# A change to a kernel

A Trainium2 kernel in raw Bass. Each change is traced through the code before it is run; then its result is given, and at the end why.

## The inputs

From the reference program:

~~~python
D_MODEL = 2048
BATCH = 1
SEQ = 256
DEPTH = 1
HEAD_DIM = 128
N_HEADS_DIFF = 6
N_HEADS_MOBA = 4
N_HEADS_DIL = 6
N_SELF_HEADS = N_HEADS_DIFF + N_HEADS_MOBA + N_HEADS_DIL
W_DIFF = N_HEADS_DIFF * HEAD_DIM
W_MOBA = N_HEADS_MOBA * HEAD_DIM
W_DIL = N_HEADS_DIL * HEAD_DIM
MIX_WIDTH = W_DIFF + W_MOBA + W_DIL
DIFF_QK_DIM = HEAD_DIM // 2
Q_BLOCK = 128
MOBA_BLOCK = 256
MOBA_TOPK = 3
MOBA_Q_CHUNK = 64
DIL_PAIRS = ((128, 1), (512, 4), (2048, 16))
DIL_BLOCK = 128
N_BUCKETS = 32
REL_MAX_DIST = 2048
N_MEM = 256
N_MEM_HEADS = 4
MEM_WIDTH = N_MEM_HEADS * HEAD_DIM
D_FF = 5632
CONV_WIDTH = 3
NORM_EPS = 1e-6
NEG_INF = -1e30
MIX_WIDTH_2 = D_MODEL
NSA_HEADS = 8
NSA_KV_HEADS = 2
HEAD_DIM_2 = MIX_WIDTH_2 // 2 // NSA_HEADS
NSA_WIDTH = NSA_HEADS * HEAD_DIM_2
GQA_GROUP = NSA_HEADS // NSA_KV_HEADS
KV_WIDTH = NSA_KV_HEADS * HEAD_DIM_2
ROPE_DIM = HEAD_DIM_2 // 4
ROPE_THETA = 500000.0
CMP_LEN = 32
CMP_STRIDE = 16
CMP_HIDDEN = 2 * HEAD_DIM_2
SEL_LEN = 64
def setup_inputs(seed=0):
    out = dict(first_inputs(seed))
    for name, value in second_inputs(seed + 1).items():
        if name != "x":
            out[name + "_2"] = value
    return out
def setup_inputs(seed=0):
    import zlib
    import numpy as np
    out = dict(_drawn_inputs(seed))
    spreads = {}
    factors = {'g_mix': 2.874,
     'diff_subln': 4.049,
     'g_cross': 8.0,
     'g_mem': 8.0,
     'g_ffn': 3.803,
     'conv_b': 8.0,
     'ff1_pre_g_2': 4.503,
     'ff1_post_g_2': 6.37,
     'mix_pre_g_2': 3.498,
     'mix_post_g_2': 13.6,
     'cmp_pos_k_2': 8.0,
     'nsa_gate_b_2': 50.085,
     'conv_b_2': 3.144,
     'rg_b_a_2': 54.164,
     'rg_b_i_2': 40.398,
     'attn_out_g_2': 27.918,
     'rec_out_g_2': 27.885,
     'ff2_pre_g_2': 22.925,
     'ff2_post_g_2': 37.391,
     'ple_pre_g_2': 34.612,
     'ple_post_g_2': 25.516,
     'cmp_pos_v_2': 6.571}
    for name, (base, spread) in spreads.items():
        noise = np.random.default_rng([zlib.crc32(name.encode()), seed]).standard_normal(out[name].shape)
        drawn = base * np.exp(spread * noise) if base else spread * noise
        out[name] = __import__('jax').numpy.asarray(drawn.astype(out[name].dtype))
    for name, factor in factors.items():
        out[name] = (out[name] * factor).astype(out[name].dtype)
    return out
~~~

## The kernel

This version passes the check below. Parts that the changes do not touch are left out, as marked.

~~~python
import math
from contextlib import ExitStack
import numpy as np
import concourse.bass as bass
from concourse import mybir
F32 = mybir.dt.float32
F32R = mybir.dt.float32r
I32 = mybir.dt.int32
ALU = mybir.AluOpType
ACT = mybir.ActivationFunctionType
AX_X = mybir.AxisListType.X
P = 128
T = 256
D = 2048
DC = D // P
FF = 5632
FC = FF // P
NB = 512
# ... lines 19 to 38 left out
PHASES = [("w_in", 5, 8), ("w_in_b", 7, 8), ("w_out", 4, 8), ("w_ckv", 2, 8), ("w_cq", 1, 8), ("w_co", 4, 2),
          ("up", 22, 8), ("down", 4, 22), ("ff1_up", 22, 8), ("ff1_down", 4, 22),
          ("in_c", 1, 8), ("nsa", 9, 0), ("wo_a", 4, 4), ("wo_r", 4, 4),
          ("ff2_up", 22, 8), ("ff2_down", 4, 22), ("ple_gate", 4, 8), ("ple_proj", 4, 1)]
PH = {}
_u = _c = 0
for _name, _cbs, _upc in PHASES:
    PH[_name] = dict(name=_name, u0=_u, c0=_c, cbs=_cbs, upc=_upc)
# ... lines 47 to 62 left out
def stage_units():
    late = [("w", e, 512 * cb, u) for e, cb in ((1, 3), (2, 4), (3, 1)) for u in range(8)]
    cmp = [("c", c, u) for c in (1, 0) for u in range(8)]
    rec = [("w", 5 + j, 2584 + 512 * j, (u + 4 * (j == 3)) % 8) for j in range(4) for u in range(8)]
# ... lines 67 to 70 left out
    return units + rec[:25] + [("r", 0), rec[25], ("r", 1)] + rec[26:]
# ... lines 72 to 76 left out
NSTART = [50, 54, 58, 62, 66, 70, 73, 77]
# ... lines 78 to 112 left out
class Chain:
# ... lines 114 to 118 left out
    def wait(self):
        self.eng.wait_ge(self.sem, self.n + self.reg)
    def __call__(self, ins):
        self.tick(ins)
        self.wait()
# ... lines 124 to 128 left out
def run_blocks(eng, ph, block, chain=None, per=0, peel=0):
# ... lines 130 to 144 left out
def program(nc, a, out):
    with ExitStack() as ctx:
# ... lines 147 to 152 left out
        for name, floats in (("raw", 4096), ("wh", 4096), ("wl", 4096), ("x", 4096), ("op", 8192),
                             ("h", FC * 512), ("vec", NVEC), ("t1", 1024), ("t2", 1024),
                             ("s", 2688), ("rstd", 256), ("rstd_mem", 256), ("ident", 128),
# ... lines 156 to 165 left out
        HR = sb("HR", "h", [P, FC, 2, T], F32R)
        HF = sb("HF", "h", [P, FC * 512])
        HFc = HF[:, :].rearrange("p (c t) -> p c t", t=T)
# ... lines 169 to 172 left out
        RSTD = sb("RSTD", "rstd", [P, T])
# ... lines 174 to 177 left out
        acc = ctx.enter_context(nc.psum_tensor("acc", [P, 8, 512], F32))
# ... lines 179 to 182 left out
        hi_done, lo_done, units_used = sem("hi_done"), sem("lo_done"), sem("units_used")
        t1_full, acc_free = sem("t1_full"), sem("acc_free")
# ... lines 185 to 192 left out
        var_ready, inv_ready, rstd_ready = sem("var_ready"), sem("inv_ready"), sem("rstd_ready")
# ... lines 194 to 227 left out
        def bank_of(g):
            return 4 * ((g + 1) % 2) if g < PH["in_c"]["c0"] else 4 * (g % 2)
        def t1_count(g):
            return g + 1 - (0 if g < 5 else 11 if g < 76 else 28)
        def stat_bank(ph):
            return (bank_of(ph["c0"]) + 4) % 8 + 3
# ... lines 234 to 237 left out
        def block_of(ph, c):
            return dict(u0=ph["u0"] + c * ph["upc"], upc=ph["upc"])
# ... lines 240 to 242 left out
        NORMS = ["mix", "mem", "cross", "ffn", "final", "ff1_pre", "ff1_post", "mix_pre",
                 "attn", "rec", "mix_post", "ff2_pre", "ff2_post", "ple_pre", "ple_post"]
        N = {n: i for i, n in enumerate(NORMS)}
# ... lines 246 to 249 left out
        SRC = {n: 4 * i for i, n in enumerate(["ffn", "final", "ff1_pre", "mix_pre", "ff2_pre",
# ... lines 251 to 270 left out
        maps_of = [[m for m, (pp, _) in enumerate(maps) if pp == p] for p in range(16)]
# ... lines 272 to 282 left out
        OF = 37
# ... lines 284 to 298 left out
        POSF, TURNS, RED = (HF[0:32, NP + T * k:NP + T * (k + 1)] for k in (1, 2, 3))
# ... lines 300 to 305 left out
        T1R = sb("T1R", "t1", [P, 4, T], F32R)
        T2R = sb("T2R", "t2", [P, 4, T], F32R)
        XCH = [(T1R if c < 4 else T2R)[:, c % 4, :] for c in range(8)]
        XCL = [HR[:, c // 2, c % 2, :] for c in XC_LO]
        XC = HFc[:, OF + 8:OF + 16, :]
# ... lines 311 to 317 left out
        def _(sp):
# ... lines 319 to 321 left out
            def load(u, more, src):
# ... lines 323 to 325 left out
                w = src.shape[-1]
                sp.dma_start(raw[:, s, :].rearrange("p (k n) -> p k n", n=w), src).then_inc(raw_full[s], 16)
            def stream(name, col, weight, rows=256, width=NB):
                ph = PH[name]
                def block(c, i):
                    for u in range(ph["upc"]):
# ... lines 332 to 334 left out
                        src = w[u * rows:(u + 1) * rows, bass.ds(first, width)]
                        load(ph["u0"] + c * ph["upc"] + u, i * (2 * ph["upc"]),
                             src.rearrange("(k p) n -> p k n", p=P))
# ... lines 338 to 344 left out
            for s in range(56):
                cb, r = LATE_COLS[s // 8], s % 8
                load(PH["w_in_b"]["u0"] + s, 0,
                     a["w_in"][256 * r:256 * r + 256, NB * cb:NB * cb + NB].rearrange("(k p) n -> p k n", p=P))
            for s, (c, r) in enumerate(OUT_UNITS):
                load(PH["w_out"]["u0"] + s, 0,
# ... lines 351 to 356 left out
            stream("ff1_up", *pairs(a["ff1_w_gate_2"], a["ff1_w_up_2"]))
            stream("ff1_down", *plain(a["ff1_w_down_2"]))
            stream("in_c", *plain(a["w_in_2"], 1024))
            for s, unit in enumerate(STAGE):
                if unit[0] == "w":
                    _, _, col, u = unit
                    src = a["w_in_2"][256 * u:256 * u + 256, col:col + NB].rearrange("(k p) n -> p k n", p=P)
                elif unit[0] == "c":
                    src = a[("cmp_k_w1_2", "cmp_v_w1_2")[unit[1]]][512 * unit[2]:512 * unit[2] + 512, :]\
                        .rearrange("(l p) n -> p l n", p=P)
                elif unit[0] == "g":
                    src = a["w_in_2"][1024 * unit[1]:1024 * unit[1] + 1024, 2560:2560 + P].rearrange("(k p) n -> p k n", p=P)
                else:
                    src = a[("rg_w_a_2", "rg_w_i_2")[unit[1]]].rearrange("h i j -> i h j")
                load(PH["nsa"]["u0"] + s, 0, src)
            for name, row in (("wo_a", 0), ("wo_r", 1024)):
                for n in range(16):
                    c, u = n // 4, n % 4
                    load(PH[name]["u0"] + n, 0,
                         a["w_out_2"][row + 256 * u:row + 256 * u + 256, NB * c:NB * c + NB]
                         .rearrange("(k p) n -> p k n", p=P))
            stream("ff2_up", *pairs(a["ff2_w_gate_2"], a["ff2_w_up_2"]))
            stream("ff2_down", *plain(a["ff2_w_down_2"]))
            stream("ple_gate", *plain(a["w_ple_gate_2"]))
            stream("ple_proj", *plain(a["w_ple_proj_2"]))
            for g in range(4):
                sp.wait_ge(out_done, g + 1)
                sp.dma_start(out.rearrange("(c p) t -> p c t", p=P)[:, 4 * g:4 * g + 4, :],
                             X[:, 4 * g:4 * g + 4, :]).then_inc(out_stored, 16)
# ... lines 386 to 396 stand in the diff
                width = 1024 // (8 if tiles == 1 else 2)
                chunks = 1024 // width
                def block(c, i):
                    g = ph["c0"] + c
                    if g == 1:
                        pe.wait_ge(rt_sb, 1)
                    if g >= 2:
                        pe.wait_ge(acc_free, i * 2 + (g - 1))
                    b = bank_of(g)
                    for u in range(ph["upc"]):
                        n = ph["u0"] + c * ph["upc"] + u
                        s = n % SLOTS
                        ready(u)
                        pe.wait_ge(lo_done, i * (2 * ph["upc"]) + (n + 1))
                        for k in range(chunks):
                            x = opr(chunks * u + k)
                            last = u == ph["upc"] - 1 and k == chunks - 1
# ... lines 414 to 424 left out
                        mm.then_inc(units_used, 1)
                    if norm and isinstance(i, int) and c == 0:
                        stat(norm, colsum, bank=stat_bank(ph))
# ... lines 428 to 436 left out
            def unit(n, g, ks, first, last):
# ... lines 438 to 448 left out
                mm.then_inc(units_used, 1)
# ... lines 450 to 505 left out
            for s in range(56):
                g, u = PH["w_in_b"]["c0"] + s // 8, s % 8
                if u == 0:
                    pe.wait_ge(acc_free, g - 1)
                unit(PH["w_in_b"]["u0"] + s, g, [OPR[:, 2 * u + k, :, :] for k in range(2)], u == 0, u == 7)
                attention(s)
            for s, (c, r) in enumerate(OUT_UNITS):
                g = PH["w_out"]["c0"] + c
                first, last = s in (0, 6, 16, 24), s in (13, 15, 23, 31)
                if first:
                    pe.wait_ge(acc_free, g - 1)
                pe.wait_ge(xs_lo, XS["attn1"] + (13 if r in (3, 4) else 9 if r >= 5 else 3))
                unit(PH["w_out"]["u0"] + s, g, [HR[:, OUT_AT[2 * r + k], :, :] for k in range(2)], first, last)
                attention(56 + s)
                if s == 25:
                    stat("mem", colsum)
            gemm("w_ckv", lambda k: OPR[:, k, :, :], lambda u: pe.wait_ge(xs_lo, XS["mem"] + 16))
            gemm("w_cq", lambda k: HR[:, k, :, :], lambda u: pe.wait_ge(xs_lo, XS["cross"] + 2 * (u + 1)))
            pe.wait_ge(acc_free, PH["w_cq"]["c0"])
            stat("cross", colsum, bank=stat_bank(PH["w_cq"]))
# ... lines 526 to 553 left out
                if h >= 2:
                    pe.wait_ge(xs_lo, XS["catt"] + h - 1)
                for kt in range(2):
                    mm = pe.matmul(acc[:, 4 + h % 2, 0:T], mv[:, h, kt, :], PTm[h % 2][:, kt * T:(kt + 1) * T],
                                   start=(kt == 0), stop=(kt == 1))
                mm.then_inc(m_o, 1)
            pe.wait_ge(m_vnat, 2)
            m_scores(0)
            for h in range(4):
                if h + 1 < 4:
                    m_scores(h + 1)
                m_turn(h)
                m_values(h)
            pe.wait_ge(xs_lo, XS["catt"] + 4)
            gemm("w_co", *from_op(XS["catt"]))
            def from_hidden(f):
                return (lambda k: HR[:, k, :, :]), (lambda u: pe.wait_ge(hid_lo, 11 * f + u // 2 + 1))
            gemm("up", *from_op(XS["ffn"]), norm="ffn")
            gemm("down", *from_hidden(0))
            stat("final", colsum)
            gemm("ff1_up", *from_op(XS["ff1"]), norm="ff1_pre")
            gemm("ff1_down", *from_hidden(1))
            stat("ff1_post", colsum)
            gemm("in_c", *from_op(XS["mixp"]), norm="mix_pre")
            n0, g0 = PH["nsa"]["u0"], PH["nsa"]["c0"]
            kTc = HF[:, NC:NC + 30]
            vcn = HF[0:NCMP, NC + 30:NC + 286].rearrange("p (g d) -> p g d", g=2)
            vsw = HF[:, NV:NV + 1024].rearrange("p (b g t d) -> p b g t d", b=2, g=2, t=2)
            swap = HF[0:32, OF * T:OF * T + 32]
            def gate_unit(n, g, u):
                s = n % SLOTS
                pe.wait_ge(lo_done, n + 1)
                for k in range(8):
                    x, first, last = OPR[:, 8 * u + k, :, :], u == 0 and k == 0, u == 1 and k == 7
                    w_hi, w_lo, dst = wh[:, s, k * P:(k + 1) * P], wl[:, s, k * P:(k + 1) * P], shared_tile(g, 0)
                    pe.matmul(dst, w_hi, x[:, 0, :], start=first, stop=False, skip_group_check=True)
                    pe.matmul(dst, w_hi, x[:, 1, :], start=False, stop=False, skip_group_check=True)
                    mm = pe.matmul(dst, w_lo, x[:, 0, :], start=False, stop=last, skip_group_check=True)
                mm.then_inc(units_used, 1)
            def cmp_unit(n, c, u):
                s = n % SLOTS
                if u == 0:
# ... lines 596 to 605 left out
                mm.then_inc(units_used, 1)
            def gate_pairs(n, r):
# ... lines 608 to 610 left out
                for j in range(4):
                    q = 4 * r + j
                    if q == 0:
                        pe.wait_ge(acc_free, g0 + 8)
# ... lines 615 to 626 left out
                mm.then_inc(units_used, 1)
# ... lines 628 to 669 left out
            def rope(step):
                if step in TURNS_OF_ROPE:
# ... lines 672 to 675 left out
                    else:
                        pe.wait_ge(acc_free, g0 + (0, 1, 1, 2, 3, 4, 4)[j])
# ... lines 678 to 688 left out
            def turn_values(b):
                if b == 0:
                    pe.wait_ge(rope_rd, 4)
                else:
                    pe.wait_ge(v_nat, 17)
                    pe.wait_ge(acc_free, g0 + 3)
# ... lines 695 to 720 left out
            for s, item in enumerate(STAGE):
                n = n0 + s
                if item[0] == "w":
                    _, e, _, u = item
                    first, last = u == (4 if e == 8 else 0), u == (3 if e == 8 else 7)
                    if first:
                        pe.wait_ge(acc_free, g0 + e - 1)
# ... lines 728 to 730 left out
                elif item[0] == "g":
                    if item[1] == 0:
                        pe.wait_ge(acc_free, g0 + 3)
# ... lines 734 to 737 left out
                if s in (25, 38):
                    turn_values((25, 38).index(s))
                compressed(s)
                if s == 50:
                    pe.wait_ge(c_kv, 1)
                    pe.wait_ge(gt_sig, 1)
                    for t in range(2):
                        mm = pe.transpose(acc[:, 7, 24 * t:24 * t + 24], HFc[0:24, ZG, t * P:(t + 1) * P],
                                          ident[0:24, 0:24])
                    mm.then_inc(gt_tp, 1)
                if s - 4 in NSTART:
                    n_values(NSTART.index(s - 4))
                if s - 3 in NSTART:
                    n_turn(NSTART.index(s - 3))
                if s in NSTART:
                    n_scores(NSTART.index(s))
            for n in range(16):
                c, u = n // 4, n % 4
                if u == 0:
                    pe.wait_ge(acc_free, PH["wo_a"]["c0"] + c - 1)
# ... lines 758 to 765 stand in the diff
                    pe.wait_ge(acc_free, PH["wo_r"]["c0"] + c - 1)
                pe.wait_ge(xs_lo, XS["nsa"] + 8 + 2 * u + 2)
# ... lines 768 to 774 stand in the diff
            stat("ff2_post", colsum)
            gemm("ple_gate", *from_op(XS["ple"]), norm="ple_pre")
            gemm("ple_proj", lambda k: HR[:, 8 + k, :, :], lambda u: pe.wait_ge(xs_lo, XS["p"] + 1))
            stat("ple_post", colsum)
        @block.scalar
        def _(act):
            act.dma_start(vec[:, :], a["vec"]).then_inc(vec_loaded, 16)
            act.dma_start(SM[0:24, 56:57], a["gate_b"]).then_inc(gb_loaded, 16)
            act.dma_start(ident[:, :], a["cst"][:, 0:P]).then_inc(cst_loaded, 16)
            act.dma_start(HF[0:32, 0:16], a["table"]).then_inc(tab_loaded, 16)
            act.dma_start(HF[0:32, 512:1024], a["onehot"]).then_inc(tab_loaded, 16)
            act.dma_start(HF[0:16, 1024:1536], a["diag"]).then_inc(tab_loaded, 16)
            act.dma_start(T2[:, 0, :], a["lam"].rearrange("a n -> (a n)").partition_broadcast(P))\
               .then_inc(lam_loaded, 16)
            def split(u, i, upc=0):
                s = u % SLOTS
                act.wait_ge(raw_full[s], i * (2 * upc * 16 // SLOTS) + 16 * (u // SLOTS + 1))
                if u >= SLOTS:
                    act.wait_ge(units_used, i * (2 * upc) + (u - SLOTS + 1))
                act.activation(wh[:, s, :], raw[:, s, :], ACT.Copy).then_inc(hi_done, 1)
            def splits(ph, c, i, first=0, end=None):
                for u in range(first, end or ph["upc"]):
                    n = ph["u0"] + c * ph["upc"] + u + LEAD
                    if n < UNITS:
                        split(n, i, ph["upc"])
            def take(ph, c, i, tiles=4, used=None):
                g = ph["c0"] + c
                if used is None:
                    act.wait_ge(units_used, i * (2 * ph["upc"]) + (ph["u0"] + (c + 1) * ph["upc"]))
                else:
                    act.wait_ge(units_used, used)
                if g >= 1:
                    act.wait_ge(acc_free, i * 2 + g)
                b = bank_of(g)
# ... lines 809 to 819 left out
            def std(name, dst=RSTD, factor=1.0):
                act.wait_ge(inv_ready, N[name] + 1)
                act.activation(dst[:, :], S[:, 2304:2304 + T], ACT.Sqrt, scale=factor * factor)\
                   .then_inc(rstd_ready, 1)
            def prep(src, gain, dst, norm=None, ph=None, sq=None):
                for c in range(DC):
                    if ph and c >= 6 and c % 2 == 0:
                        split(ph["u0"] + LEAD + c // 2 - 3, 0)
                    if norm == "cross" and c % 4 == 0:
                        act.wait_ge(acc_free, PH["w_out"]["c0"] + c // 4 + 1)
                    elif norm and c % 4 == 0:
                        act.wait_ge(ssq_src, SRC[norm] + c // 4 + 1)
                    act.activation(dst(c), src(c), ACT.Copy, scale=v(gain, c)).then_inc(xs_hi, 1)
                if ph:
                    for u in range(DC // 2 - 3, ph["upc"]):
                        split(ph["u0"] + LEAD + u, 0)
# ... lines 836 to 866 left out
            def q_rev(p):
# ... lines 868 to 870 left out
                elif p == 6:
                    act.wait_ge(acc_free, PH["w_in_b"]["c0"] + 5)
                elif p == 12:
                    act.wait_ge(acc_free, PH["w_in_b"]["c0"] + 7)
# ... lines 875 to 893 left out
            def o_hi(p):
                act.wait_ge(a_o, p + 1)
                src = acc[:, 7, 0:T][:, ::-1]
                h = HEADS[p]
                if h < 6:
                    act.activation(HFc[:, VC[h], :], src, ACT.Copy).then_inc(d_o, 1)
                else:
                    act.activation(HR[:, OUT_AT[h], 0, :], src, ACT.Copy).then_inc(xs_hi, 1)
            def attention(step):
# ... lines 903 to 917 left out
                for j in range(3):
# ... lines 919 to 922 left out
                    if step == 32 + 3 * j:
                        act.wait_ge(d_mix, j + 1)
                        act.activation(HR[:, 2 * j:2 * j + 2, 0, :], sq.rearrange("p (c t) -> p c t", t=T), ACT.Copy)\
# ... lines 926 to 929 left out
            for s in range(STEPS):
                split(PH["w_in_b"]["u0"] + s + LEAD, 0)
# ... lines 932 to 943 left out
            act.wait_ge(units_used, PH["w_ckv"]["u0"])
            prep(lambda c: X[:, c, :], "g_cross", lambda c: HR[:, c, 0, :], "cross", PH["w_ckv"], "cross")
# ... lines 946 to 971 left out
            def ff_up(name, f, conv, norm):
                ph = PH[name]
                def pair(j, i):
# ... lines 975 to 997 left out
                    act.activation(HR[:, bass.ds(i * 4 + 4 * j, 4), 0, :], T2[:, :, :], ACT.Copy).then_inc(hid_hi, 1)
# ... lines 999 to 1003 left out
            std("final")
            prep(lambda c: X[:, c, :], "ff1_pre_g_2", lambda c: OPR[:, c, 0, :], "ff1_pre", PH["ff1_up"], "ff1_pre")
            ff_up("ff1_up", 1, False, "ff1_pre")
            gemm("ff1_down")
            std("ff1_post", factor=0.5)
            prep(lambda c: X[:, c, :], "mix_pre_g_2", lambda c: OPR[:, c, 0, :], "mix_pre", PH["in_c"], "mix_pre")
            act.dma_start(HF[0:32, OF * T:OF * T + 33], a["cst"][0:32, CST_SWAP:CST_SWAP + 33]).then_inc(mask_loaded, 16)
            act.dma_start(HF[:, NT:NT + 444], a["cst"][:, CST_MASK:CST_MASK + 444]).then_inc(mask_loaded, 16)
            act.dma_start(POS[:, :], a["pos"].partition_broadcast(32)).then_inc(pos_loaded, 16)
            gemm("in_c", norm="mix_pre")
            n0, g0 = PH["nsa"]["u0"], PH["nsa"]["c0"]
# ... lines 1015 to 1032 left out
            def n_out(h):
                act.wait_ge(n_o, h + 1)
                act.activation(HFc[:, OF + h, :], acc[:, 6, 0:T], ACT.Copy).then_inc(n_of, 1)
            def gate_sigmoids(r, pairs):
                for j in pairs:
# ... lines 1038 to 1040 left out
                    else:
                        act.wait_ge(units_used, n0 + (76, 78)[r])
# ... lines 1043 to 1047 left out
            def attn_hi(c):
                act.wait_ge(n_of, c + 1)
                act.activation(OPR[:, 8 + c, 0, :], HFc[:, OF + c, :], ACT.Copy, scale=v("attn_out_g_2", c))\
                   .then_inc(xs_hi, 1)
            for s in range(84):
                if s in (75, 77):
                    gate_sigmoids((75, 77).index(s), (0, 1, 2))
# ... lines 1055 to 1071 left out
                if s in (26, 46):
                    c = 1 if s == 26 else 0
                    act.wait_ge(units_used, n0 + s + 1)
                    act.activation(CHID[c], acc[0:30, 4 + c, 0:T], ACT.Gelu_apprx_tanh).then_inc(c_gelu, 1)
                if s == 49:
                    act.wait_ge(gb_loaded, 16)
                    act.wait_ge(acc_free, g0 + 5)
                    act.activation(HFc[0:24, ZG, :], HFc[0:24, ZG, :], ACT.Sigmoid,
                                   bias=SM[0:24, 56:57]).then_inc(gt_sig, 1)
                if s - 4 in NSTART:
                    n_out(NSTART.index(s - 4))
                if s - 3 in NSTART:
                    n_copy(NSTART.index(s - 3))
                if s in NSTART:
                    n_exp(NSTART.index(s))
                if s in CONV0:
                    act.wait_ge(acc_free, g0 + (6 if s < 60 else 7))
                    for k in CONV0[s]:
                        act.activation(XC[:, k, :], HFc[:, ZX + k, :], ACT.Identity,
                                       scale=v("conv_w_2", 24 + k), bias=v("conv_b_2", k)).then_inc(r_c0, 1)
                if s - 1 in TAPS:
                    k = TAPS[s - 1]
                    act.wait_ge(r_xc, k + 1)
                    act.wait_ge(rope_done, 7)
                    act.activation(XCH[k], XC[:, k, :], ACT.Copy).then_inc(xc_hi, 1)
                if s in (75, 77):
                    gate_sigmoids((75, 77).index(s), (3,))
                if s >= 80:
                    act.wait_ge(units_used, n0 + 80)
                    attn_hi(2 * (s - 80))
                    attn_hi(2 * (s - 80) + 1)
            def rec_hi(c):
                act.activation(OPR[:, c, 0, :], XC[:, c, :], ACT.Copy, scale=v("rec_out_g_2", c)).then_inc(xs_hi, 1)
# ... lines 1105 to 1111 stand in the diff
                    act.wait_ge(units_used, n0 + 84)
                    act.activation(A_, LA, ACT.Exp).then_inc(r_a, 1)
                if n == 4:
                    act.wait_ge(r_ix, 1)
                    act.activation(XC, LA, ACT.Tanh, scale=-1.0).then_inc(r_a, 1)
                    act.wait_ge(r_a, 2)
                    act.activation(LA, LA, ACT.Exp, scale=2.0).then_inc(r_a, 1)
                if n == 6:
                    act.wait_ge(r_w, 1)
                    act.activation(XC, LA, ACT.Sqrt).then_inc(r_sw, 1)
                if n == 7:
                    zy = HFc[:, ZY:ZY + 8, :]
                    act.activation(zy, zy, ACT.Gelu_apprx_tanh).then_inc(r_gel, 1)
                if n >= 12:
                    if n == 12:
                        act.wait_ge(r_h, 1)
                    rec_hi(2 * (n - 12))
                    rec_hi(2 * (n - 12) + 1)
# ... lines 1130 to 1136 stand in the diff
            ff_up("ff2_up", 2, False, "ff2_pre")
            gemm("ff2_down")
            std("ff2_post", factor=0.5)
            prep(lambda c: X[:, c, :], "ple_pre_g_2", lambda c: OPR[:, c, 0, :], "ple_pre", PH["ple_gate"], "ple_pre")
            act.dma_start(HF[:, 12288:12800].rearrange("p (c t) -> p c t", t=T),
                          a["p"].rearrange("(c p) t -> p c t", p=P)).then_inc(p_loaded, 16)
            act.wait_ge(p_loaded, 16)
            act.activation(HR[:, 8:10, 0, :], HF[:, 12288:12800].rearrange("p (c t) -> p c t", t=T),
                           ACT.Copy).then_inc(xs_hi, 1)
            def gate_after(c, i):
                act.wait_ge(pg_pre, i * 2 + (c + 1))
                g = HFc[:, bass.ds(i * 8 + 4 * c, 4), :]
                act.activation(g, g, ACT.Sigmoid).then_inc(pg_sig, 1)
            gemm("ple_gate", gate_after, norm="ple_pre")
            gemm("ple_proj")
            std("ple_post")
        @block.vector
        def _(dve):
# ... lines 1155 to 1162 left out
            def splits(ph, c, i, first=0, end=None):
                for u in range(first, end or ph["upc"]):
                    n = ph["u0"] + c * ph["upc"] + u + LEAD
                    if n < UNITS:
                        split(n, i, ph["upc"])
            def collect(ph, c, i, dst, tiles=4):
                g = ph["c0"] + c
                dve.wait_ge(t1_full, i * 2 + t1_count(g))
                b = bank_of(g)
                dve.tensor_tensor(dst, acc[:, b:b + tiles, 0:T], T1[:, 0:tiles, :], ALU.add).then_inc(acc_free, 1)
            def collected(ph, c, i):
                dve.wait_ge(acc_free, i * 2 + (ph["c0"] + c + 1))
            def gemm(name, evac, norm=None):
                ph = PH[name]
                def block(c, i):
                    if norm and isinstance(i, int) and c == 0:
                        fold(norm)
                        rstd(norm, bank=stat_bank(ph))
# ... lines 1181 to 1184 left out
            def scaled(first, rstd, before, tiles=4, done=proj_out):
                def evac(ph, c, i):
# ... lines 1187 to 1189 left out
                    dve.tensor_tensor(HFc[:, bass.ds(i * 8 + (first + 4 * c), tiles), :], T2[:, 0:tiles, :],
                                      bc(rstd[:, :], tiles), ALU.mult).then_inc(done, 1)
# ... lines 1192 to 1203 left out
            def fold(name, last=None):
                if last is not None:
                    chain(dve.tensor_tensor(T2[:, :, :], last, last, ALU.mult))
                if name in POOLED:
                    dve.wait_ge(ssq_done, POOLED[name] + 1)
                if last is not None:
                    chain(dve.tensor_tensor(T2[:, :, :], T2[:, :, :], SSQ4, ALU.add))
                    chain(dve.tensor_tensor(S[:, 2048:2560].rearrange("p (c t) -> p c t", t=T), T2[:, 0:2, :],
                                            T2[:, 2:4, :], ALU.add))
                else:
                    chain(dve.tensor_tensor(S[:, 2048:2560], S[:, 0:512], S[:, 512:1024], ALU.add))
                dve.tensor_tensor(S[:, 1024:1280], S[:, 2048:2304], S[:, 2304:2560], ALU.add)\
                   .then_inc(colsum_ready, 1)
            def rstd(name, width=D, bank=7, wait=True):
                n = N[name]
                var = S[:, 2304:2304 + T]
                dve.wait_ge(stat_ready, n + 1)
                dve.tensor_scalar(var, acc[:, bank, 0:T], 1.0 / width, EPS, ALU.mult, ALU.add).then_inc(var_ready, 1)
                dve.wait_ge(var_ready, n + 1)
                dve.reciprocal(var, var).then_inc(inv_ready, 1)
                if wait:
                    dve.wait_ge(rstd_ready, n + 1)
# ... lines 1226 to 1229 left out
            def prep(first, src, gain, dst, ph=None, update=None, sq=None):
                for c in range(DC):
                    if ph and c >= 6 and c % 2 == 0:
                        split(ph["u0"] + LEAD + c // 2 - 3, 0)
# ... lines 1234 to 1236 left out
                    dve.scalar_tensor_tensor(dst[:, c, 1, :], src(c), v(gain, c), dst[:, c, 0, :].bitcast(F32),
                                             ALU.mult, ALU.subtract).then_inc(xs_lo, 1)
                if ph:
                    for u in range(DC // 2 - 3, ph["upc"]):
                        split(ph["u0"] + LEAD + u, 0)
# ... lines 1242 to 1247 left out
            def post_norm(y, first, gain, done, before=0):
                def update(g):
# ... lines 1250 to 1255 left out
                    chain.wait()
# ... lines 1257 to 1326 left out
            def o_lo(p):
                if p >= 6:
                    at = OUT_AT[HEADS[p]]
                    dve.wait_ge(xs_hi, XS["attn1"] + 3 + p - 5)
                    dve.tensor_tensor(HR[:, at, 1, :], acc[:, 7, 0:T][:, ::-1],
                                      HR[:, at, 0, :].bitcast(F32), ALU.subtract).then_inc(xs_lo, 1)
            def sub_norm(step):
                for j in range(3):
# ... lines 1335 to 1347 left out
                    if step == 33 + 3 * j:
                        dve.wait_ge(xs_hi, XS["attn1"] + j + 1)
                        dve.tensor_tensor(HR[:, 2 * j:2 * j + 2, 1, :], sq.rearrange("p (c t) -> p c t", t=T),
                                          HR[:, 2 * j:2 * j + 2, 0, :].bitcast(F32), ALU.subtract).then_inc(xs_lo, 1)
            def evac_in(e):
                g, cb = PH["w_in_b"]["c0"] + e, LATE_COLS[e]
                dve.wait_ge(units_used, PH["w_in_b"]["u0"] + 8 * e + 8)
                dve.tensor_tensor(HFc[:, 4 * cb:4 * cb + 4, :], shared_tiles(g), bc(RSTD[:, :], 4), ALU.mult)\
                   .then_inc(acc_free, 1)
            def evac_out(c, s):
                dve.wait_ge(units_used, PH["w_out"]["u0"] + s + 1)
                x = X[:, 4 * c:4 * c + 4, :]
                dve.tensor_tensor(x, shared_tiles(PH["w_out"]["c0"] + c), x, ALU.add).then_inc(acc_free, 1)
            for s in range(STEPS):
                if s < 56 and s % 8 == 7:
                    evac_in(s // 8)
                if s - 56 in (13, 15, 23, 31):
                    evac_out((13, 15, 23, 31).index(s - 56), s - 56)
# ... lines 1366 to 1371 left out
                split(PH["w_in_b"]["u0"] + s + LEAD, 0)
# ... lines 1373 to 1386 left out
                if s == 79:
                    fold("mem")
                if s == 81:
                    rstd("mem")
            prep(XS["cross"], lambda c: X[:, c, :], "g_cross", HR, PH["w_ckv"], sq="cross")
# ... lines 1392 to 1396 left out
            fold("cross")
            rstd("cross", bank=stat_bank(PH["w_cq"]))
# ... lines 1399 to 1426 left out
            def ff_up(name, f, conv, norm):
                ph = PH[name]
                def pair(j, i):
                    n = 11 * f + j + 1
                    if j == 0:
                        fold(norm)
                        rstd(norm, bank=stat_bank(ph))
# ... lines 1434 to 1438 left out
                    if conv:
# ... lines 1440 to 1447 left out
                        chain.wait()
# ... lines 1449 to 1459 left out
                    dve.tensor_tensor(HR[:, bass.ds(i * 4 + 4 * j, 4), 1, :], T2[:, :, :],
                                      HR[:, bass.ds(i * 4 + 4 * j, 4), 0, :].bitcast(F32), ALU.subtract)\
# ... lines 1462 to 1469 left out
            gemm("down", residual("final"))
            dve.wait_ge(ssq_src, SRC["final"] + 4)
            fold("final", X[:, 12:16, :])
            rstd("final")
# ... lines 1474 to 1481 left out
            prep_x(XS["ff1"], "ff1_pre_g_2", PH["ff1_up"], "ff1_pre", final_scale)
            ff_up("ff1_up", 1, False, "ff1_pre")
            gemm("ff1_down", to_y(Y, 0))
            dve.wait_ge(acc_free, PH["in_c"]["c0"])
            fold("ff1_post", Y[:, 12:16, :])
            rstd("ff1_post")
            prep_x(XS["mixp"], "mix_pre_g_2", PH["in_c"], "mix_pre",
                   post_norm(Y, 0, "ff1_post_g_2", ssq_src, SRC["mix_pre"]))
            gemm("in_c", scaled(8, RSTD, 8), norm="mix_pre")
            n0, g0 = PH["nsa"]["u0"], PH["nsa"]["c0"]
# ... lines 1492 to 1498 left out
            def rotary_angles():
# ... lines 1500 to 1502 left out
                chain(dve.tensor_scalar(POSF, POSF, HF[0:32, OF * T + 32:OF * T + 33], None, ALU.mult))
                chain(dve.tensor_scalar(TURNS, POSF, 1.0 / (2 * math.pi), 12582912.0, ALU.mult, ALU.add))
                chain(dve.tensor_scalar(TURNS, TURNS, -12582912.0, None, ALU.add))
                src = POSF
                for part in (6.28125, 1.9350051879882812e-3, 2.0 * math.pi - 6.28125 - 1.9350051879882812e-3):
                    chain(dve.scalar_tensor_tensor(RED, TURNS, -part, src, ALU.mult, ALU.add))
                    src = RED
# ... lines 1510 to 1530 left out
            def rotate(j, chunk, bank):
# ... lines 1532 to 1536 left out
                dve.tensor_tensor(part, acc[0:32, bank, :].rearrange("p (c t) -> p c t", t=T),
# ... lines 1538 to 1564 left out
            def n_max(h):
# ... lines 1566 to 1570 left out
                chain.wait()
# ... lines 1572 to 1577 left out
            def n_weights(h):
                dve.wait_ge(n_p, h + 1)
                if h >= 1:
                    dve.wait_ge(n_pn, h)
                chain(dve.reciprocal(SM[:, 24:30], SM[:, NSUM[h % 2]:NSUM[h % 2] + 6]))
                gz = SM[:, 32:38]
                chain(dve.tensor_tensor(gz.rearrange("p (n t) -> p n t", t=2),
                                        SM[:, 24:30].rearrange("p (n t) -> p n t", t=2),
                                        gates[:, 3 * h:3 * h + 3, :], ALU.mult))
                if h >= 2:
                    dve.wait_ge(n_tp, h - 1)
                e, pn = nsa_e[h % 2], nsa_p[h % 2]
                for i, (lo, hi) in enumerate(SEG):
                    if i < 2:
                        ins = dve.scalar_tensor_tensor(pn[:, lo:hi], e[:, lo:hi], gz[:, i:i + 1],
                                                       HF[:, NT + 414 + NCMP * i:NT + 414 + NCMP * (i + 1)],
                                                       ALU.mult, ALU.mult)
                    else:
                        ins = dve.tensor_scalar(pn[:, lo:hi], e[:, lo:hi], gz[:, i:i + 1], None, ALU.mult)
                    if i < 5:
                        chain.tick(ins)
                ins.then_inc(n_pn, 1)
            def evac_stage(e, step):
                dve.wait_ge(units_used, n0 + step + 1)
                n, c = (1, STAGE_DST[e]) if e == 4 else (4, STAGE_DST[e])
                src = shared_tiles(g0 + e)[:, 0:n, :]
                dve.tensor_tensor(HFc[:, c:c + n, :], src, bc(RSTD[:, :], n), ALU.mult).then_inc(acc_free, 1)
            def attn_lo(c):
                dve.wait_ge(xs_hi, XS["nsa"] + c + 1)
                dve.scalar_tensor_tensor(OPR[:, 8 + c, 1, :], HFc[:, OF + c, :], v("attn_out_g_2", c),
                                         OPR[:, 8 + c, 0, :].bitcast(F32), ALU.mult, ALU.subtract)\
                   .then_inc(xs_lo, 1)
            dve.memset(CBRT[:, :, 960:CBW].bitcast(F32), 0.0).then_inc(cb_zero, 1)
            dve.wait_ge(proj_out, 9)
# ... lines 1612 to 1619 stand in the diff
                if s == 0:
                    windows(1)
                if s == 1:
                    rotary_angles()
                if s == 2:
                    windows_lo(1)
                if s - 1 in TURNS_OF_ROPE:
                    rotate(*TURNS_OF_ROPE[s - 1])
                if s == 6:
                    windows(0)
                if s == 8:
                    windows_lo(0)
                if s == 16:
                    softplus()
                if s in (26, 39):
                    b = (26, 39).index(s)
# ... lines 1636 to 1669 left out
            def recurrence(n):
# ... lines 1671 to 1673 left out
                if n == 5:
                    dve.wait_ge(r_a, 3)
                    dve.scalar_tensor_tensor(LA, LA, 1.0, XC, ALU.add, ALU.mult).then_inc(r_w, 1)
                if n == 7:
                    dve.wait_ge(r_sw, 1)
                    dve.wait_ge(r_ix, 1)
                    dve.tensor_tensor(IX, IX, XC, ALU.mult).then_inc(r_ix, 1)
                    dve.wait_ge(r_ix, 2)
                if n in (8, 9):
                    for c in range(4 * (n - 8), 4 * (n - 8) + 4):
                        chain.tick(dve.tensor_tensor_scan(XC[:, c, :], A_[:, c, :], IX[:, c, :], 0.0,
                                                          ALU.mult, ALU.add))
                if n == 10:
                    chain.wait()
                    dve.wait_ge(r_gel, 1)
                    dve.tensor_tensor(XC, XC, HFc[:, ZY:ZY + 8, :], ALU.mult).then_inc(r_h, 1)
# ... lines 1690 to 1710 stand in the diff
                        dve.wait_ge(xs_hi, XS["nsa"] + 8 + c + 1)
# ... lines 1712 to 1717 stand in the diff
                    c = n // 4
                    dve.wait_ge(units_used, ph["u0"] + n + 1)
                    dve.wait_ge(rstd_ready, N["rec"] + 1)
                    dve.tensor_tensor(T2[:, :, :], shared_tiles(ph["c0"] + c), bc(RSTDM[:, :], 4), ALU.mult)\
                       .then_inc(acc_free, 1)
                    dve.wait_ge(acc_free, ph["c0"] + c + 1)
# ... lines 1724 to 1731 stand in the diff
            dve.wait_ge(acc_free, PH["ff2_up"]["c0"])
            fold("mix_post", HFc[:, 12:16, :])
            rstd("mix_post")
            prep_x(XS["ff2"], "ff2_pre_g_2", PH["ff2_up"], "ff2_pre",
                   post_norm(HFc, 0, "mix_post_g_2", ssq_src, SRC["ff2_pre"]))
            ff_up("ff2_up", 2, False, "ff2_pre")
            gemm("ff2_down", to_y(Y, 0))
            dve.wait_ge(acc_free, PH["ple_gate"]["c0"])
            fold("ff2_post", Y[:, 12:16, :])
            rstd("ff2_post")
            prep_x(XS["ple"], "ple_pre_g_2", PH["ple_gate"], "ple_pre",
                   post_norm(Y, 0, "ff2_post_g_2", ssq_src, SRC["ple_pre"]))
            dve.wait_ge(xs_hi, XS["p"] + 1)
            dve.tensor_tensor(HR[:, 8:10, 1, :], HF[:, 12288:12800].rearrange("p (c t) -> p c t", t=T),
                              HR[:, 8:10, 0, :].bitcast(F32), ALU.subtract).then_inc(xs_lo, 1)
            gemm("ple_gate", scaled(0, RSTD, 0, done=pg_pre), norm="ple_pre")
# ... lines 1748 to 1756 left out
            fold("ple_post", HFc[:, 32:36, :])
            rstd("ple_post")
# ... lines 1759 to 1762 left out
        def _(gp):
# ... lines 1764 to 1766 left out
            def squares(name, groups, ready, first, step=1):
                n = N[name]
                if n >= 1:
                    gp.wait_ge(var_ready, n)
                for g, src in enumerate(groups):
                    gp.wait_ge(ready, first + step * g)
                    if g == 0:
                        ins = gp.tensor_tensor(ssq, src, src, ALU.mult)
                    else:
                        chain(gp.tensor_tensor(sq, src, src, ALU.mult))
# ... lines 1777 to 1786 left out
            squares("final", four(X, n=3), ssq_src, SRC["final"] + 1)
            squares("ff1_post", four(Y, n=3), acc_free, PH["ff1_down"]["c0"] + 1)
            squares("attn", four(HFc, OF, 1), n_of, 8, 0)
            squares("rec", four(HFc, OF + 8, 1), r_h, 1, 0)
            squares("mix_post", four(HFc, n=3), wo_done, 1)
            squares("ff2_post", four(Y, n=3), acc_free, PH["ff2_down"]["c0"] + 1)
# ... lines 1793 to 1797 left out
def kernel(**inputs):
# ... lines 1799 to 1811 left out
    arrays["vec"] = _np.ascontiguousarray(_np.concatenate(
        [_np.asarray(inputs[name]).reshape(-1, P) for name, _ in VECS], axis=0).T)
# ... lines 1814 to 1820 left out
~~~

## The check

Each version is built for the chip and then run in the instruction-level simulator with its race detector on. The run must end, and the outputs must be finite and agree with the reference within bounds. A version can fail by a data race, a semaphore race, a deadlock, NaN or inf, wrong values, a read of memory that it has not written, or a refusal by the build. The simulator fills memory that was never written with NaN and refuses most reads of bytes that still belong to an earlier tile.

## Change 1, to the kernel above

~~~diff
--- before.py
+++ after.py
@@ -386,11 +386,12 @@
             sp.wait_ge(out_stored, 16 * 4)
         @block.tensor
         def _(pe):
-            def stat(name, src, bank=7):
+            def stat(name, src, bank=7, wait=True):
                 pe.wait_ge(colsum_ready, N[name] + 1)
                 pe.wait_ge(ones_set, 1)
                 pe.matmul(acc[:, bank, 0:T], ones[:, :], src, start=True, stop=True).then_inc(stat_ready, 1)
-                pe.wait_ge(var_ready, N[name] + 1)
+                if wait:
+                    pe.wait_ge(var_ready, N[name] + 1)
             colsum = S[:, 1024:1280]
             def gemm(name, opr, ready, tiles=4, norm=None, after=None):
                 ph = PH[name]
@@ -758,8 +759,8 @@
                 pe.wait_ge(xs_lo, XS["nsa"] + 2 * u + 2)
                 unit(PH["wo_a"]["u0"] + n, PH["wo_a"]["c0"] + c, [OPR[:, 8 + 2 * u + k, :, :] for k in range(2)],
                      u == 0, u == 3)
-                if n == 1:
-                    stat("attn", colsum)
+                if n == 3:
+                    stat("attn", colsum, wait=False)
             for n in range(16):
                 c, u = n // 4, n % 4
                 if u == 0:
@@ -768,7 +769,9 @@
                 unit(PH["wo_r"]["u0"] + n, PH["wo_r"]["c0"] + c, [OPR[:, 2 * u + k, :, :] for k in range(2)],
                      u == 0, u == 3)
                 if n == 1:
-                    stat("rec", colsum)
+                    pe.wait_ge(var_ready, N["attn"] + 1)
+                    stat("rec", colsum, wait=False)
+            pe.wait_ge(var_ready, N["rec"] + 1)
             stat("mix_post", colsum)
             gemm("ff2_up", *from_op(XS["ff2"]), norm="ff2_pre")
             gemm("ff2_down", *from_hidden(2))
@@ -1105,7 +1108,7 @@
             ph = PH["wo_a"]
             for n in range(16):
                 split(ph["u0"] + n + LEAD, 0)
-                if n == 2:
+                if n == 3:
                     std("attn")
                 if n == 3:
                     act.wait_ge(r_la, 1)
@@ -1130,7 +1133,7 @@
             ph = PH["wo_r"]
             for n in range(16):
                 split(ph["u0"] + n + LEAD, 0)
-                if n == 2:
+                if n == 1:
                     std("rec", RSTDM)
             std("mix_post")
             prep(lambda c: X[:, c, :], "ff2_pre_g_2", lambda c: OPR[:, c, 0, :], "ff2_pre", PH["ff2_up"], "ff2_pre")
@@ -1612,8 +1615,8 @@
             for s in range(84):
                 if s in STAGE_END:
                     evac_stage(STAGE_END[s], s)
-                if s - 3 in NSTART:
-                    n_weights(NSTART.index(s - 3))
+                if s - 2 in NSTART:
+                    n_weights(NSTART.index(s - 2))
                 if s in NSTART:
                     n_max(NSTART.index(s))
                 split(n0 + s + LEAD, 0)
@@ -1690,21 +1693,20 @@
                     dve.wait_ge(r_h, 1)
             ph = PH["wo_a"]
             for n in range(16):
-                if n % 4 == 3:
-                    c = n // 4
-                    dve.wait_ge(units_used, ph["u0"] + n + 1)
-                    dve.wait_ge(rstd_ready, N["attn"] + 1)
+                if n in (6, 7, 11, 15):
+                    c = (6, 7, 11, 15).index(n)
+                    dve.wait_ge(units_used, ph["u0"] + 4 * c + 4)
                     dve.tensor_tensor(HFc[:, 4 * c:4 * c + 4, :], shared_tiles(ph["c0"] + c), bc(RSTD[:, :], 4),
                                       ALU.mult).then_inc(acc_free, 1)
                 if n == 0:
                     attn_lo(6)
                     attn_lo(7)
                 split(ph["u0"] + n + LEAD, 0)
-                if n == 0:
+                if n == 1:
                     dve.wait_ge(n_of, 8)
                     fold("attn", HFc[:, OF + 4:OF + 8, :])
-                if n == 1:
-                    rstd("attn", 1024, wait=False)
+                if n == 4:
+                    rstd("attn", 1024)
                 recurrence(n)
                 if n >= 12:
                     for c in (2 * (n - 12), 2 * (n - 12) + 1):
@@ -1712,6 +1714,7 @@
                         dve.scalar_tensor_tensor(OPR[:, c, 1, :], XC[:, c, :], v("rec_out_g_2", c),
                                                  OPR[:, c, 0, :].bitcast(F32), ALU.mult, ALU.subtract)\
                            .then_inc(xs_lo, 1)
+            fold("rec", HFc[:, OF + 12:OF + 16, :])
             ph = PH["wo_r"]
             for n in range(16):
                 if n % 4 == 3:
@@ -1724,8 +1727,6 @@
                     y = HFc[:, 4 * c:4 * c + 4, :]
                     dve.tensor_tensor(y, y, T2[:, :, :], ALU.add).then_inc(wo_done, 1)
                 split(ph["u0"] + n + LEAD, 0)
-                if n == 0:
-                    fold("rec", HFc[:, OF + 12:OF + 16, :])
                 if n == 1:
                     rstd("rec", 1024, wait=False)
             dve.wait_ge(wo_done, 4)
~~~

### Trace

1. The hunks, in the diff's order.
- `stat` gains `wait=True`; with `wait=False` the PE skips its `var_ready` wait. Touches PSUM bank 7.
- PE, `wo_a`: `stat("attn")` moves from n == 1 to n == 3, without its wait.
- PE, `wo_r`: a `var_ready` wait for "attn" before `stat("rec", wait=False)`, and a `var_ready` wait for "rec" before `stat("mix_post")`.
- ACT, `wo_a`: `std("attn")` moves from n == 2 to n == 3. It waits on `inv_ready`, reads `S[:, 2304:2560]`, writes RSTD and increments `rstd_ready`.
- ACT, `wo_r`: `std("rec", RSTDM)` moves from n == 2 to n == 1.
- DVE, nsa: `n_weights` moves from three steps after its NSTART entry to two.
- DVE, `wo_a`: evacuations move from n = 3, 7, 11, 15 to 6, 7, 11, 15 and lose the `rstd_ready` wait; `fold("attn")` moves from n == 0 to 1; `rstd("attn")` moves from 1 to 4 with `wait=True`.
- DVE: `fold("rec")` moves from n == 0 of `wo_r` to just before that loop.

2. Does dropping the wait in `stat` let the PE overwrite bank 7 early? Summing the `cbs` column gives `wo_a` groups 85 to 88 and `wo_r` groups 89 to 92. The next writer of `acc[:, 7, 0:T]` shown is `stat("rec")`, now preceded by `pe.wait_ge(var_ready, N["attn"] + 1)`. The one after is `stat("mix_post")`, preceded by the wait for "rec". The reader is `dve.tensor_scalar(var, acc[:, bank, 0:T], ...).then_inc(var_ready, 1)`, so both rewrites come after the read. Which banks the `wo_a` units use depends on `shared_tiles`, whose definition is left out. Its users run beside reads of banks 4 to 7 in nsa, but the exact banks are not printed.

3. Does `stat` at n == 3 find its operand? It waits for `colsum_ready >= N["attn"] + 1`. DVE increments that at the end of `fold("attn")`, now at n == 1, after its split of unit u0 + 1 + LEAD. DVE needs `n_of >= 8` and the pooled squares for it, neither of which depends on `stat("attn")`. The PE's units 0 to 3 need `xs_lo` through `XS["nsa"] + 8`, which `attn_lo(6)` and `attn_lo(7)` complete at n == 0. The PE therefore reaches the statistic, and `stat_ready` rises.

4. Which comes first in each queue, on ACT and on DVE, around the moved reciprocal? ACT's loop over n reads:
`split(ph["u0"] + n + LEAD, 0)` then `if n == 3: std("attn")`.
So its order is split 0+LEAD, 1+LEAD, 2+LEAD, 3+LEAD, then `std("attn")`, then split 4+LEAD. `std` starts with `act.wait_ge(inv_ready, N[name] + 1)`, and ACT cannot issue split 4+LEAD until that is met.
DVE's loop reads: evacuation at listed n, then `split(ph["u0"] + n + LEAD, 0)`, then `if n == 4: rstd("attn", 1024)`. So its order is splits 0+LEAD to 3+LEAD, split 4+LEAD, then `rstd("attn")`. The increment `dve.reciprocal(var, var).then_inc(inv_ready, 1)` sits inside that `rstd`.

5. Does DVE's split of unit 4+LEAD depend on ACT's split of the same unit? The DVE `split` body is among lines left out. What is printed: ACT writes `wh[:, s, :]` from `raw` and increments `hi_done`; the PE multiplies `w_hi` and `w_lo`, waiting only for `lo_done`. The PE reads `wh` behind `lo_done` alone, so in the passing kernel `lo_done` must follow `hi_done`. Also `wl` is the remainder of `raw` after `wh`, as `prep` shows for activations: DVE subtracts `dst[:, c, 0, :]` that ACT wrote. DVE's split of a unit must therefore wait for `hi_done` of that unit. The indices match: both engines use `u0 + n + LEAD`, with the same LEAD.

6. Following the cycle with numbers, relative to u0 of `wo_a`. ACT finishes hi of unit 3+LEAD, then stops in `std("attn")` for `inv_ready = N["attn"] + 1`. DVE finishes lo of unit 3+LEAD at n = 3, enters n = 4, and stops in the split for hi of unit 4+LEAD. That hi is ACT's next split, behind `std`. The `inv_ready` increment is DVE's next block, behind the split. Neither can move. No other increment of `inv_ready` is shown: only `rstd` makes it, on DVE. `hi_done` is a running count over units, so nothing else on ACT supplies the missing one.

7. Was this cycle present before the change? ACT waited at n == 2, after split 2+LEAD, and DVE produced at n == 1, after split 1+LEAD. DVE needed only a hi that ACT had issued one step earlier, so it was open. The rest keeps that direction: ACT waits for `r_w` at n == 6, produced by DVE at n == 5; ACT waits for `r_h` at n == 12, produced at n == 10. The new pair is the other way round: consumer at ACT's step 3, producer at DVE's step 4.

8. Does the PE rescue it? The PE runs units up to 3+LEAD at most, then waits for `lo_done` of 4+LEAD, which DVE has not made. At unit 4 it would also wait for `acc_free` to reach 85 (`c0 + 1 - 1`), a count already supplied by nsa. It adds no increment of `inv_ready` or `hi_done`, so it only joins the stall.

9. The remaining places. `std("rec")` at ACT n == 1 follows split 1+LEAD; DVE's `rstd("rec")` at n == 1 also follows split 1+LEAD, so it needs only the hi ACT has just issued: open. `fold("rec")` before the loop writes `S[:, 2048:2560]`, which overlaps `var`; the new `wait=True` in `rstd("attn")` places `rstd_ready`, and so ACT's Sqrt read, ahead of it. That same wait covers the evacuations at n = 6, 7, 11, 15, which read RSTD and no longer wait for it themselves.

10. `n_weights(h)` two steps after its start: DVE reaches s = 52 for h = 0 and waits `n_p >= 1`, coming from ACT's step 50. Its wait precedes DVE's split at 52, and ACT's step 50 does not need that split. With starts 70 and 73, h = 5 now lands at 72, before `n_max(6)` at 73, so the order of calls holds. It reads `gates`; the lines that fill it, between the PE transposes at s == 50 and this call, are left out, so whether that moved read is still ordered is not shown.

11. Weighing. The stall in steps 4 to 6 does not depend on the schedule: two in-order queues each hold the increment the other needs. The one unseen link, that DVE's split waits for `hi_done`, is forced by the PE's reading `wh` behind `lo_done`. The `gates` read earlier in the run is only a possibility. The forecast is a hang in `wo_a`, with ACT in `std("attn")` at n = 3 and DVE in its split at n = 4.

Verdict before the run: it deadlocks (chance of passing: 4 in 100).

### Result

The version deadlocked.

~~~text
DeadlockException: Deadlock detected!
simulate(): machine quiescent with 9 timeline(s) still parked — deadlock:
  Core 0: DVE waits for ACT, ACT waits for DVE.
  The program has branches, so an instruction said to be still to come may never run.
  Core 0: DVE is stuck at I-20432 (TensorTensor, kernel.py:1164): hi_done (Sem104) is 788 and must be >= 789. ACT I-16975 (Activation, kernel.py:797) would add 1, but comes 5 instructions after I-16969, where ACT is stuck; 135 more instructions would add to it.
  Core 0: ACT is stuck at I-16969 (Activation, kernel.py:825): inv_ready (Sem131) is 8 and must be >= 9. DVE I-20436 (Reciprocal, kernel.py:1226) would add 1, but comes 2 instructions after I-20432, where DVE is stuck; 6 more instructions would add to it.
  Core 0: PL is stuck at I-21325 (EventSemaphore, just before kernel.py:1775): var_ready (Sem130) is 8 and must be >= 9. DVE I-20434 (TensorScalarPtr, kernel.py:1224) would add 1, but comes 1 instruction after I-20432, where DVE is stuck; 6 more instructions would add to it.
  Core 0: PE is stuck at I-11725 (EventSemaphore, just before kernel.py:445): acc_free (Sem108) is 85 and must be >= 86. DVE I-20443 (TensorTensor, kernel.py:1699) would add 1, but comes 6 instructions after I-20432, where DVE is stuck; 21 more instructions would add to it.
  Core 0: SP is stuck at I-1591 (DMA
~~~

## Trying a fix

Steps 4 to 6 found this: DVE lacks `hi_done` 789, which ACT adds behind `std("attn")`, and ACT lacks `inv_ready` 9, which DVE adds in `rstd("attn")`. The repair must put ACT's split of unit 4+LEAD ahead of that wait; moving `std` keeps DVE's new placement.

~~~diff
--- before.py
+++ after.py
@@ -1109,5 +1109,5 @@
             for n in range(16):
                 split(ph["u0"] + n + LEAD, 0)
-                if n == 3:
+                if n == 4:
                     std("attn")
                 if n == 3:
~~~

ACT now issues split 4+LEAD before `std("attn")`, so DVE can finish its split, run the reciprocal and receive `rstd_ready`. ACT's `r_la` wait at n == 3 now precedes `std`; the passing kernel already needed it met before split 4+LEAD. `std` still precedes the `r_ix` wait. The main remaining risk is the earlier `n_weights`, whose `gates` values may be stale, and a race hidden in left-out lines. Passing is likely. Chance of passing: 82 in 100.

The patched version passed the check.

The run confirms that moving ACT's consumer to n == 4 clears the deadlock; the patched version was not run on a chip. It cures the fault with no added wait and keeps every DVE move. It gives up the change's ACT placement at n == 3, since `std("attn")` now follows one more split. Its forecast leaned on left-out lines for `gates`; the outputs agreed with the reference. The sentence before the patch that the repair must put ACT's split of unit 4+LEAD ahead of the wait is too strong: moving DVE's `rstd("attn", 1024)` to n == 3 would also break this cycle by the printed order, since ACT issues split 3+LEAD before `std("attn")`; that was not run.

## Why change 1 failed

The deciding rule is that a producer must not be queued behind work that its consumer issues only after waiting for it. It comes from the code and the message. Before the change, DVE's reciprocal at n == 1 came ahead of ACT's wait at n == 2.

A chip would hang too (not run). The Trainium skill's TensorE page makes the ACT and DVE queues strict FIFO, and its page on debugging hangs names unsatisfiable semaphore waits as a cause.

The trace in hindsight. Steps 4 to 6 decided it. The counts agree: the `wo_a` units start at 780, and 788 high halves put the missing one at n = 4 with a LEAD of 4.

Step 8 is false in "then waits for `lo_done` of 4+LEAD". PE stopped earlier, before unit 8 at c = 2, at `acc_free` 85 needing 86, which DVE I-20443 would add.

Step 5 rested on the left-out split body; the message's `hi_done` wait at I-20432 settles it. Step 10's doubt over `gates` is answered as far as the check goes: the patched version keeps `n_weights` two steps after its start, and it passed with no race reported and its outputs within bounds.

To carry over. When a wait, or the increment it needs, is moved between steps of loops that two in-order engines run in parallel, list each engine's order around the wait and the increment, and check that nothing up to the increment needs, directly or through another engine, what the consumer issues after that wait.
